# A change to a kernel

A Trainium2 kernel in raw Bass. Each change is traced through the code before it is run; then its result is given, and at the end why.

## The inputs

From the reference program:

~~~python
D_MODEL = 1024
BATCH = 1
SEQ = 128
DEPTH = 2
DEC_BATCH = 1
DEC_SEQ = 128
PAST_LEN = 128
GRID_W = 64
D_CONV = 512
N_HEADS = 8
HEAD_DIM = 64
V_DIM = 2 * HEAD_DIM
ATTN_W = N_HEADS * V_DIM
AXIS_DIM = HEAD_DIM // 2
ROPE_BASE = 10000.0
Q_BLOCK = 128
D_FF = 2816
N_EXPERTS = 8
TOP_K = 2
D_FF_EXPERT = 1408
N_DENSE = (DEPTH + 1) // 2
N_MOE = DEPTH // 2
ALPHA = (2 * DEPTH) ** 0.25
BETA = (8 * DEPTH) ** -0.25
LN_EPS = 1e-5
D_IN = 3 * D_CONV + 3 * ATTN_W + 2 * D_MODEL
IN_SPLITS = [D_CONV, 2 * D_CONV, 3 * D_CONV, 3 * D_CONV + ATTN_W, 3 * D_CONV + 2 * ATTN_W,
             3 * D_CONV + 3 * ATTN_W, 3 * D_CONV + 3 * ATTN_W + D_MODEL]
kernel_name = 'hybrid_diffusion_conv_diffattn_step'
_drawn_inputs = setup_inputs
def setup_inputs(seed: int = 0) -> dict:
    key = jax.random.key(seed)
    ks = iter(jax.random.split(key, 40))
    def nrm(shape, scale):
        return jax.random.normal(next(ks), shape, jnp.float32) * scale
    d = D_MODEL
    return {
        'x_prompt': nrm((BATCH, SEQ, d), 1.0),
        'x_sample': nrm((DEC_BATCH, DEC_SEQ, d), 1.0),
        'cache_k': nrm((DEC_BATCH, DEPTH, N_HEADS, PAST_LEN, V_DIM), 1.0),
        'cache_v': nrm((DEC_BATCH, DEPTH, N_HEADS, PAST_LEN, V_DIM), 1.0),
        'c': nrm((DEC_BATCH, d), 1.0),
        'c_ctx': nrm((d,), 1.0),
        'ln_in_g': 1.0 + nrm((d,), 0.02),
        'ln_in_b': nrm((d,), 0.02),
        'ada_w': nrm((DEPTH, d, 6 * d), 0.5 * d ** -0.5),
        'ada_b': nrm((DEPTH, 6 * d), 0.02),
        'w_in': nrm((DEPTH, d, D_IN), d ** -0.5),
        'conv_w': nrm((DEPTH, 3, D_CONV), 0.5),
        'conv_b': nrm((DEPTH, D_CONV), 0.02),
        'w_conv_out': nrm((DEPTH, D_CONV, d), D_CONV ** -0.5),
        'lam_q1': nrm((DEPTH, HEAD_DIM), 0.1),
        'lam_k1': nrm((DEPTH, HEAD_DIM), 0.1),
        'lam_q2': nrm((DEPTH, HEAD_DIM), 0.1),
        'lam_k2': nrm((DEPTH, HEAD_DIM), 0.1),
        'subln_g': 1.0 + nrm((DEPTH, V_DIM), 0.02),
        'w_attn_out': nrm((DEPTH, ATTN_W, d), ATTN_W ** -0.5),
        'w_out': nrm((DEPTH, d, d), BETA * d ** -0.5),
        'ln1_g': 1.0 + nrm((DEPTH, d), 0.02),
        'ln1_b': nrm((DEPTH, d), 0.02),
        'ln2_g': 1.0 + nrm((DEPTH, d), 0.02),
        'ln2_b': nrm((DEPTH, d), 0.02),
        'ffn_w_gate': nrm((N_DENSE, d, D_FF), d ** -0.5),
        'ffn_w_up': nrm((N_DENSE, d, D_FF), d ** -0.5),
        'ffn_w_down': nrm((N_DENSE, D_FF, d), BETA * D_FF ** -0.5),
        'moe_router': nrm((N_MOE, d, N_EXPERTS), d ** -0.5),
        'moe_w_gate': nrm((N_MOE, N_EXPERTS, d, D_FF_EXPERT), d ** -0.5),
        'moe_w_up': nrm((N_MOE, N_EXPERTS, d, D_FF_EXPERT), d ** -0.5),
        'moe_w_down': nrm((N_MOE, N_EXPERTS, D_FF_EXPERT, d), BETA * D_FF_EXPERT ** -0.5),
    }
def setup_inputs(seed=0):
    import zlib
    import numpy as np
    out = dict(_drawn_inputs(seed))
    spreads = {}
    factors = {'ln_in_b': 2.677,
     'conv_b': 31.312,
     'lam_q1': 7.013,
     'lam_k1': 8.0,
     'lam_q2': 6.765,
     'lam_k2': 8.0,
     'subln_g': 39.687,
     'ln_in_g': 2.774}
    for name, (base, spread) in spreads.items():
        noise = np.random.default_rng([zlib.crc32(name.encode()), seed]).standard_normal(out[name].shape)
        drawn = base * np.exp(spread * noise) if base else spread * noise
        out[name] = __import__('jax').numpy.asarray(drawn.astype(out[name].dtype))
    for name, factor in factors.items():
        out[name] = (out[name] * factor).astype(out[name].dtype)
    return out
~~~

## The kernel

This version passes the check below. Parts that the changes do not touch are left out, as marked.

~~~python
import math
from contextlib import ExitStack
import concourse.bass as bass
from concourse import mybir
F32 = mybir.dt.float32
F32R = mybir.dt.float32r
ALU = mybir.AluOpType
ACT = mybir.ActivationFunctionType
AX_X = mybir.AxisListType.X
P = 128
D = 1024
KD = D // P
T = 128
G = 2
DEPTH = 2
# ... lines 16 to 24 left out
COL = 512
D_IN = 6656
IN_BLOCKS = D_IN // COL
ADA_BLOCKS = 6 * D // COL
QUAD = 4
FIRST = 4
FIRST_POS = 3
GROUPS = [(i, i + 1) for i in range(FIRST)] + [(4 * i, 4 * i + 4) for i in range(1, 4)] + [(16, 18), (18, 20), (20, 22), (22, 24)]
LN_GROUP = {1: 7, 2: 8}
ROWS_AT = (0, 1, 0, 1, 0, 1, 1, 1, 1, 0, 1)
LATE = 22
# ... lines 36 to 41 left out
PARTS = 4
# ... lines 43 to 46 left out
JOBS = HEADS * G
IDLE = 8
PASSES = NE + 3
B_GB, B_GC, B_U, B_Q, B_K, B_V, B_GCONV, B_GATTN = 0, 1, 2, 3, 5, 7, 9, 11
# ... lines 51 to 54 left out
def program(nc, a, out):
    with ExitStack() as ctx:
# ... lines 57 to 72 left out
        ident = sb("ident", [P, P])
        ada_rows = sb("ada_rows", [P, 2, COL])
        ada_sums = sb("ada_sums", [P, 4, G * QUAD])
        cond = sb("cond", [P, G, KD])
        cond_st = sb("cond_st", [P, KD, 32 + G * (QUAD - 1)])
# ... lines 78 to 105 left out
        before = sb("before", [P, P])
# ... lines 107 to 117 left out
        bank = [ctx.enter_context(nc.psum_tensor(f"bank{i}", [P, COL], F32)) for i in range(8)]
# ... lines 119 to 121 left out
        flat = work[:, :, :].rearrange("p b n -> p (b n)")
        xhat_at = [flat[:, b * 1024:(b + 2) * 1024].rearrange("p (g d) -> p g d", g=G) for b in (B_GB, B_V, B_GCONV, B_V)]
        modulated = flat[:, B_Q * 1024:(B_Q + 2) * 1024].rearrange("p (g k t) -> p g k t", g=G, k=KD)
        gate_bc = [[flat[:, b * 1024:(b + 1) * 1024] for b in bs] for bs in ((B_K, B_K + 1), (B_U, B_GATTN + 1))]
        h = flat[:, B_GCONV * 1024:B_GCONV * 1024 + G * FF].rearrange("p (g f) -> p g f", g=G)
        tokens = flat[:, B_K * 1024:(B_K + 2) * 1024].rearrange("p (g d) -> p g d", g=G)
        raw_xT = tokens.rearrange("p g (k t) -> p g k t", t=T)
        slot_no = cache[:, 0, 0, :]
        last_terms = cache[:, 0, 3:3 + 2 * G, :].rearrange("p (i g) t -> p i g t", i=2)
        last_sel, last_selT = cache[:, 1, 0:G, :], cache[:, 1, G:2 * G, :]
        first_sel = cache[:, 0, 1:1 + G, :]
        x_slot, y_slot = tokens[:, 0, :], tokens[:, 1, :]
        best_y = [flat[:, b * 1024:(b + 2) * 1024].rearrange("p (g d) -> p g d", g=G) for b in (B_Q, B_V)]
        att = flat[:, B_GATTN * 1024:(B_GATTN + 2) * 1024]
        e_buf = att[:, 0:1024].rearrange("p (b s k) -> p b s k", b=2, s=2)
        p_buf = att[:, 1024:1536].rearrange("p (b k) -> p b k", b=2)
        pT_buf = att[:, 1536:2048].rearrange("p (b k) -> p b k", b=2)
        first_rows = flat[:, 12288:12288 + 3 * P]
        vec_rows, bias_rows, c_rows = (flat[:, 12288 + i * P:12288 + (i + 1) * P] for i in range(3))
        ln_gb = [flat[:, b * 1024:(b + 2) * 1024].rearrange("p (w d) -> p w d", w=2) for b in (B_GCONV, 0, 0, 0, 0)]
        rope_t = flat[:, B_U * 1024:(B_U + 1) * 1024]
        sq = lamv[:, 0:2, :].rearrange("p a d -> p (a d)")
        def blk(b, g):
            return work[:, b, g * COL:(g + 1) * COL]
        def four(b):
            return b[:, :].rearrange("p (k t) -> p k t", t=T)
        def conv_res(c):
            return work[:, B_U, c * G * T:(c + 1) * G * T].rearrange("p (g t) -> p g t", g=G)
# ... lines 150 to 158 stand in the diff
            return (bank[0], bank[1]) if pos % 2 == 0 else (bank[6], bank[7])
        def head_of(j):
            return 4 * (j // 8) + j % 4
        def lam_init(l):
            return 0.8 - 0.6 * math.exp(-0.3 * l)
        def head(b0, j):
            return work[:, b0 + j // 8, (j % 8) * VD:(j % 8 + 1) * VD]
        raw_in = [[sem(f"raw_in{i}_{u}") for u in range(2)] for i in range(SLOTS)]
        hi_done = sem("hi_done")
        lo_done = sem("lo_done")
        parts_free = sem("parts_free")
        in_out0 = sem("in_out0")
        in_out1 = sem("in_out1")
        ld_vec, ld_small, ld_lam = sem("ld_vec"), sem("ld_small"), sem("ld_lam")
        ld_x = [sem("ld_x0"), sem("ld_x1")]
        ld_first = sem("ld_first")
        early_in = [sem(f"early_in{i}") for i in range(3)]
        unit_in = [[sem(f"unit_in{i}{j}") for j in range(PARTS // 2)] for i in range(FIRST_POS)]
        rows_clear, turned_kept, first_coef, first_act, first_dve, first_hi, first_ok = (
            sem(n) for n in ("rows_clear", "turned_kept", "first_coef", "first_act", "first_dve", "first_hi", "first_ok"))
        ld_c, ld_cache, ld_ln = sem("ld_c"), sem("ld_cache"), sem("ld_ln")
        stored, kv_kept = sem("stored"), sem("kv_kept")
        ident_ok, const_ok = sem("ident_ok"), sem("const_ok")
        pool_s, dve_s, act_s = sem("pool_s"), sem("dve_s"), sem("act_s")
        c_t, silu_ok, cond_zero, ada_sum, ada_out = (
            sem(n) for n in ("c_t", "silu_ok", "cond_zero", "ada_sum", "ada_out"))
        vec_t, vec_ok = sem("vec_t"), sem("vec_ok")
# ... lines 186 to 188 left out
        xhat_t, mod_act, mod_dve, mod_hi, mod_ok = (sem(n) for n in ("xhat_t", "mod_act", "mod_dve", "mod_hi", "mod_ok"))
# ... lines 190 to 200 left out
        spare = [ada_rows[:, 0, :], ada_rows[:, 1, :], qkT[:, :, :].rearrange("p y n -> p (y n)")[:, 0:COL],
# ... lines 202 to 216 left out
        xt_t, xt_ok, mask_ok, pos_mm, plan_ok, rows_ok = (sem(n) for n in ("xt_t", "xt_ok", "mask_ok", "pos_mm", "plan_ok", "rows_ok"))
# ... lines 218 to 258 left out
        def quad_done(l, tick):
            ends = [h for h in halves_at(l, tick) if h + 1 == 2 * GROUPS[group_of(h // (2 * QUAD))][1]]
# ... lines 261 to 275 left out
        late_halves = range(2 * LATE, 2 * DEPTH * ADA_BLOCKS)
        EMPTY_AT = [Q_LAYER * SLOTS + 2 * i + 1 for i in range(len(early) + len(late_halves))]
# ... lines 278 to 312 left out
        FULL = (COL, 4)
# ... lines 314 to 325 left out
        def multiplied(eng, q, s, unit=PARTS - 1):
# ... lines 327 to 441 left out
        def _(pool):
# ... lines 443 to 449 left out
            then(pool.memset(ident[:, :], 0.0))
            then(pool.affine_select(out=ident[:, :], in_=ident[:, :], compare_op=ALU.not_equal, fill=1.0, base=0,
# ... lines 452 to 492 left out
            for l in range(DEPTH):
# ... lines 494 to 509 left out
                pool.dma_start(gate_rows[2 * l:2 * l + gates].rearrange("n g (k d) -> k n g d", d=P),
                               ada_rows[0:KD, 0, 0:gates * G * P].rearrange("k (n g d) -> k n g d", n=gates, d=P)).then_inc(gate_kept, 16)
# ... lines 512 to 528 left out
            def late_load(i):
                n, half = divmod(late_halves[i], 2)
                k = 4 // len(late_home[i])
                for at, tile in enumerate(late_home[i]):
                    r0 = (half * 4 + at * k) * P
# ... lines 534 to 540 left out
            for g in range(G):
                pool.wait_ge(xt_ok, 2 * G)
                for i in range(2):
                    pool.indirect_dma_start(x_rows, bass.IndirectOffsetOnAxis(ap=row_no[:, i, g:g + 1], axis=0),
                                            tokens[:, g, :], None).then_inc(x_sent, 16)
            pool.wait_ge(gate_row, DEPTH + 1)
            pool.dma_start(gate_rows[3].rearrange("g (k d) -> k g d", d=P),
                           ada_rows[0:KD, 0, G * P:2 * G * P].rearrange("k (g d) -> k g d", d=P)).then_inc(gate_kept, 16)
# ... lines 549 to 566 left out
        def _(act):
# ... lines 568 to 572 left out
            def hi(q, s, units=range(PARTS), kind=FULL):
                for unit in units:
                    at, n = cut(kind, unit)
                    r, half, turn = ring(q, s, unit // 2)
                    if unit % 2 == 0:
                        act.wait_ge(raw_in[r][half], turn * 16)
                    act.wait_ge(parts_free, q * (PARTS * SLOTS) + (PARTS * s + unit + 1))
                    at += half * 2 * UNIT
                    nc.scalar.activation(w_hi[:, unit, 0:n], raw[:, r, at:at + n], ACT.Copy).then_inc(hi_done, 1)
# ... lines 582 to 584 left out
            def ln_scale(n, g):
# ... lines 586 to 588 left out
                for half in range(2):
                    at = slice(half * COL, (half + 1) * COL)
                    nc.scalar.activation(xhat_at[n][:, g, at], x[:, g, at], ACT.Identity, bias=nmr[:, g:g + 1], scale=rstd[:, g:g + 1])\
                        .then_inc(xhat_ok, 1)
            def modulate(n, g, half=0):
                act.wait_ge(xhat_t, 2 * (G * n + g) + half + 1)
                for k in range(4 * half, 4 * half + 4):
                    ins = nc.scalar.activation(modulated[:, g, k, :], bank[4 * g + half][:, k % 4 * T:(k % 4 + 1) * T], ACT.Identity,
                                               bias=modB[:, n, k, g:g + 1], scale=modA[:, n, k, g:g + 1])
                ins.then_inc(mod_act, 1)
            def modulated_hi(n, g, half):
                act.wait_ge(mod_act, G * (n - 1) + g + 1)
                if half:
                    act.wait_ge(mod_dve, G * (n - 1) + g + 1)
                at = slice(4 * half, 4 * half + 4)
                nc.scalar.activation(xT_hi[:, at, g, :], modulated[:, g, at, :], ACT.Copy).then_inc(mod_hi, 1)
            def to_next(n, q):
                if n % 2:
                    nc.scalar.activation(sd[:, G:G + 1], eps_c[:, 0:1], ACT.Sqrt)
                hi(q, 0, (0,))
                ln_std(n, 0)
                ln_scale(n, 0)
                act.wait_ge(coef_ok, n)
                modulate(n, 0)
                for half in range(2):
                    modulated_hi(n, 0, half)
                hi(q, 0, (1, 2, 3))
                ln_std(n, 1)
                ada_copy(LN_GROUP[n])
                ln_scale(n, 1)
                modulate(n, 1)
                for half in range(2):
                    modulated_hi(n, 1, half)
            def raw_turned_kept(i):
                act.wait_ge(raw_t, i + 1)
                nc.scalar.activation(raw_xT[:, i // 2, i % 2 * 4:i % 2 * 4 + 4, :], four(bank[4 + i]), ACT.Copy).then_inc(raw_kept, 1)
# ... lines 625 to 631 stand in the diff
            def to_experts(n, q):
                nc.scalar.activation(sd[:, G:G + 1], eps_c[:, 0:1], ACT.Sqrt)
                hi(q, 0, (0,))
                ln_std(n, 0)
                ln_scale(n, 0)
                hi(q, 0, (1,))
                for i in range(2 * G):
                    raw_turned_kept(i)
                ln_std(n, 1)
                act.wait_ge(coef_ok, n)
                modulate(n, 0)
                ln_scale(n, 1)
                modulate(n, 1)
                token_half(0, 0)
# ... lines 646 to 654 stand in the diff
                nc.scalar.activation(rs[:, 2, :], rs[:, 2, :], ACT.Exp).then_inc(r_exp, 1)
                act.sem_inc(y_sent, 16)
            def ada_copy(i):
# ... lines 658 to 664 stand in the diff
                nc.scalar.activation(ada_rows[0:KD, 0, at], bank[0][0:KD, at], ACT.Copy).then_inc(gate_row, 1)
            def expert(q, ec, last):
                for j in range(PER_EXPERT):
                    nq, ns, n = q + (j + 1) // SLOTS, (j + 1) % SLOTS, (KINDS + [FULL])[j + 1]
                    ahead = j < PER_EXPERT - 1 or not last
                    if ahead:
                        hi(nq, ns, (0, 1), n)
                    if j in (2, 4, 6):
                        c = j // 2 - 1
                        k0, k1 = DOWN[c]
                        act.wait_ge(hT_t, ec * CHUNKS + (c + 1))
                        for g in range(G):
                            ins = nc.scalar.activation(hT_hi[:, k0:k1, g, :],
                                                       bank[2 + g][:, 0:(k1 - k0) * T].rearrange("p (k t) -> p k t", t=T),
                                                       ACT.Copy)
                        ins.then_inc(hT_hi_ok, 1)
                    if ahead:
                        hi(nq, ns, (2, 3), n)
                    if j in (0, 2, 4):
                        n = WIDE[j // 2]
                        multiplied(act, q + j // SLOTS, j % SLOTS)
                        for g in range(G):
                            ins = nc.scalar.activation(h[:, g, j // 2 * COL:j // 2 * COL + n], bank[g][:, 0:n], ACT.Silu)
                        ins.then_inc(g_silu, 1)
            def gathered(p):
                for i in range(2):
                    act.wait_ge(gx_t, p + 1)
                    nc.scalar.activation(xT_hi[:, 4 * i:4 * i + 4, 0, :], four(bank[i]), ACT.Copy).then_inc(gx_hi, 1)
            def one_pass(q, p, last, first=False):
                for j in range(PER_EXPERT):
                    nq, ns, n = q + (j + 1) // SLOTS, (j + 1) % SLOTS, (PASS_KINDS + [FULL])[j + 1]
                    ahead = j < PER_EXPERT - 1 or not last
                    if j in (5, 6, 7):
# ... lines 698 to 700 left out
                        nc.scalar.activation(hT_hi[:, k0:k1, 0, :], bank[4 + c % 2][:, 0:(k1 - k0) * T].rearrange("p (k t) -> p k t", t=T),
                                             ACT.Copy).then_inc(hT_hi_ok, 1)
                    if ahead:
                        hi(nq, ns, (0, 1), n)
                    if j == 4 and first:
                        act.wait_ge(gate_t, DEPTH + 1)
                        nc.scalar.activation(ada_rows[0:KD, 0, G * P:2 * G * P], bank[5][0:KD, 0:G * P], ACT.Copy).then_inc(gate_row, 1)
                    if j == 2 and last:
                        act.wait_ge(back_t, 1)
                        nc.scalar.activation(last_selT, bank[5][:, 0:G * P].rearrange("p (g t) -> p g t", g=G), ACT.Copy)\
# ... lines 711 to 713 left out
                    if j == 8:
# ... lines 715 to 719 left out
                        nc.scalar.activation(y_slot[:, 0:COL], bank[6][:, :], ACT.Copy).then_inc(y_ok, 1)
                    if ahead:
                        hi(nq, ns, (2, 3), n)
                    if j == 7 and last:
                        for g in range(G):
                            act.wait_ge(y_in[0][g], 16)
                            nc.scalar.activation(best_y[0][:, g, :], best_y[0][:, g, :], ACT.Copy, scale=rs[:, 3, g:g + 1])\
                                .then_inc(y_gated, 1)
                    if j == 8:
                        multiplied(act, q + j // SLOTS, j % SLOTS)
                        nc.scalar.activation(y_slot[:, COL:2 * COL], bank[7][:, :], ACT.Copy).then_inc(y_ok, 1)
# ... lines 731 to 751 left out
            at = G * (QUAD - 1)
            nc.scalar.activation(cond_st[:, :, at:at + G], cond[:, :, :].rearrange("p g k -> p k g"), ACT.Copy).then_inc(silu_ok, 1)
            def first_unit_hi(n):
# ... lines 755 to 762 left out
                nc.scalar.activation(w_hi[:, n % PARTS, :], raw[:, r, c0:c0 + UNIT], ACT.Copy).then_inc(hi_done, 1)
            def first_modulated(i):
# ... lines 765 to 767 left out
                for k in range(2 * i, 2 * i + 2):
                    ins = nc.scalar.activation(modulated[:, 0, k, :], modulated[:, 0, k, :], ACT.Identity,
                                               bias=modB[:, 0, k, 0:1], scale=modA[:, 0, k, 0:1])
                ins.then_inc(first_act, 1)
                for g, done in enumerate((first_act, first_dve)):
                    act.wait_ge(done, i + 1)
                    nc.scalar.activation(xT_hi[:, ks, g, :], modulated[:, g, ks, :], ACT.Copy).then_inc(first_hi, 1)
# ... lines 775 to 781 left out
            for l in range(DEPTH):
                q0 = turn0[l]
                def evacuated(pos, as_is=False):
# ... lines 785 to 789 left out
                    if b < B_GCONV:
                        if b == B_GB:
                            act.wait_ge(x_ok, 2 * l + 1)
                        nc.scalar.activation(blk(b, 0), banks[0][:, :], ACT.Copy).then_inc(in_out0, 1)
                    elif as_is:
                        for g, kept in enumerate((in_out0, in_out1)):
                            nc.scalar.activation(blk(b, g), banks[g][:, :], ACT.Copy).then_inc(kept, 1)
# ... lines 797 to 799 left out
                def conv_part(c):
                    act.wait_ge(conv_f, KC * l + c + 1)
                    nc.scalar.activation(hT_hi[:, c, :, :], conv_res(c), ACT.Copy).then_inc(conv_hi, 1)
                def qk_kept(j):
# ... lines 804 to 807 left out
                    nc.scalar.activation(qkT[:, j % 2, 0:n], bank[QK][:, 0:n], ACT.Copy).then_inc(j_qkT, 1)
# ... lines 809 to 823 left out
                def heads_std(half):
                    act.wait_ge(j_sq, JOBS * l + JOBS // 2 * (half + 1))
                    at = slice(JOBS // 2 * half, JOBS // 2 * (half + 1))
                    nc.scalar.activation(osd[:, at], osq[:, at], ACT.Sqrt, bias=eps_c[:, 0:1], scale=1.0 / VD).then_inc(osd_ok, 1)
                def heads_turned(some):
                    for i in some:
                        act.wait_ge(oT_t, 4 * l + i + 1)
                        k0 = 4 - 4 * (i // 2)
                        nc.scalar.activation(hT_hi[:, k0:k0 + 4, i % 2, :], four(bank[i % 2]), ACT.Copy,
                                             scale=sublng[:, l:l + 1]).then_inc(oT_hi, 1)
                def merged_turned(l, some):
                    for i in some:
                        act.wait_ge(m_t, 4 * l + i + 1)
                        nc.scalar.activation(xT_hi[:, 4 * (i // 2):4 * (i // 2) + 4, i % 2, :], four(bank[i % 2]), ACT.Copy)\
                            .then_inc(m_hi, 1)
                for tick in ticks(l):
# ... lines 840 to 844 left out
                    hi(*slot(l, pos + 1), (unit,))
# ... lines 846 to 866 left out
                hi(q0, 2, (0, 1))
                heads_turned((0, 1))
                hi(q0, 2, (2, 3))
                heads_turned((2, 3))
                hi(q0 + 1, 0)
                gates_in_rows(l)
                hi(q0 + 1, 1, (0, 1, 2))
                merged_turned(l, (0, 1))
                hi(q0 + 1, 1, (3,))
                hi(q0 + 1, 2, (0, 1))
# ... lines 877 to 879 left out
                else:
                    act.wait_ge(slot_mm, 1)
                    nc.scalar.activation(slot_no, bank[2][:, P:2 * P], ACT.Copy)
                    nc.scalar.activation(r_sums[:, :, :, :].rearrange("p w g e -> p (w g e)"), bank[2][:, 0:2 * G * NE], ACT.Copy)\
                        .then_inc(slot_ok, 1)
                hi(q0 + 1, 2, (2, 3))
# ... lines 886 to 892 left out
                else:
# ... lines 894 to 904 left out
                    nc.scalar.activation(before[:, :], ident[:, :], ACT.Copy, scale=rstd[:, 0:1]).then_inc(diag_ok, 1)
                    for half in range(2):
                        act.wait_ge(fin_mm, half + 1)
                        nc.scalar.activation(x[:, 0, half * COL:(half + 1) * COL], bank[4 + half][:, :], ACT.Copy).then_inc(fin_ok, 1)
        @block.vector
        def _(dve):
# ... lines 911 to 916 left out
            def lo(q, s, units=range(PARTS), kind=FULL):
                for unit in units:
                    at, n = cut(kind, unit)
                    r, half, _ = ring(q, s, unit // 2)
                    dve.wait_ge(hi_done, q * (PARTS * SLOTS) + (PARTS * s + unit + 1))
                    at += half * 2 * UNIT
                    V.tensor_tensor(w_lo[:, unit, 0:n], raw[:, r, at:at + n], w_hi[:, unit, 0:n].bitcast(F32),
# ... lines 924 to 934 left out
            def modulate(n, g):
                dve.wait_ge(xhat_t, 2 * (G * n + g + 1))
                for k in range(4, KD):
                    ins = V.tensor_scalar(modulated[:, g, k, :], bank[4 * g + 1][:, (k - 4) * T:(k - 3) * T],
                                          modA[:, n, k, g:g + 1], modB[:, n, k, g:g + 1], ALU.mult, ALU.add)
                ins.then_inc(mod_dve, 1)
            def modulated_rests(n, g, half):
                dve.wait_ge(mod_hi, 2 * (G * (n - 1) + g) + half + 1)
                at = slice(4 * half, 4 * half + 4)
                V.tensor_tensor(xT_lo[:, at, g, :], modulated[:, g, at, :], xT_hi[:, at, g, :].bitcast(F32), ALU.subtract)\
                    .then_inc(mod_ok, 1)
            def residual_norm(n, q):
# ... lines 947 to 951 left out
                def added(g, half):
                    at = slice(half * COL, (half + 1) * COL)
                    then(V.scalar_tensor_tensor(out=x[:, g, at], in0=x[:, g, at], scalar=ALPHA, in1=gate_bc[n % 2][g][:, at],
# ... lines 955 to 1096 left out
            def late_kept():
                i = len(GROUPS) - 1
# ... lines 1099 to 1139 left out
            def expert_residual_norm(n):
# ... lines 1141 to 1147 left out
                for g in range(G):
                    for half in range(2):
                        dve.wait_ge(back_mm, 2 * g + half + 1)
                        at = slice(half * COL, (half + 1) * COL)
                        ins = V.tensor_tensor(gate_bc[n % 2][g][:, at], bank[2 * g + half][:, :], gate_bc[n % 2][g][:, at], ALU.mult)
# ... lines 1153 to 1157 left out
                for g in range(G):
# ... lines 1159 to 1167 left out
                    for half in range(2):
                        at = slice(half * COL, (half + 1) * COL)
                        V.scalar_tensor_tensor(out=x[:, g, at], in0=x[:, g, at], scalar=rstd[:, g:g + 1], in1=ln_gb[2 * DEPTH][:, 1, at],
# ... lines 1171 to 1189 left out
            V.memset(cond_st[:, :, :], 0.0).then_inc(cond_zero, 1)
# ... lines 1191 to 1193 left out
            def ada_keep(i, cols):
                ada_summed(i, cols)
                b0, b1 = GROUPS[i]
# ... lines 1197 to 1201 left out
            def ada_summed(i, cols):
                v0, n = GROUPS[i][0] % QUAD, GROUPS[i][1] - GROUPS[i][0]
# ... lines 1204 to 1226 left out
            def first_modulated(i):
                for k in range(2 * i, 2 * i + 2):
                    ins = V.tensor_scalar(modulated[:, 1, k, :], modulated[:, 1, k, :], modA[:, 0, k, 1:2], modB[:, 0, k, 1:2],
                                          ALU.mult, ALU.add)
                ins.then_inc(first_dve, 1)
            def first_rests(i):
                ks = slice(2 * i, 2 * i + 2)
                for g in range(G):
                    dve.wait_ge(first_hi, G * i + g + 1)
                    V.tensor_tensor(xT_lo[:, ks, g, :], modulated[:, g, ks, :], xT_hi[:, ks, g, :].bitcast(F32), ALU.subtract)\
# ... lines 1237 to 1247 left out
            for half in range(2):
                at = slice(half * COL, (half + 1) * COL)
                V.tensor_scalar(xhat_at[0][:, 1, at], x[:, 1, at], rstd[:, 1:2], nmr[:, 1:2], ALU.mult, ALU.add).then_inc(xhat_ok, 1)
            dve.wait_ge(vec_t, 1)
            then(V.tensor_copy(biasT[:, :], bank[6][:, P:2 * P]))
            for g in range(G):
                for half in range(2):
                    dve.wait_ge(xhat_t, 2 * g + half + 1)
                    V.tensor_copy(modulated[:, g, 4 * half:4 * half + 4, :], four(bank[4 * g + half])).then_inc(turned_kept, 1)
# ... lines 1257 to 1293 left out
            for l in range(DEPTH):
# ... lines 1295 to 1304 left out
                def conv(c):
# ... lines 1306 to 1308 left out
                    t = bank[ADA][:, :].rearrange("p (w g t) -> p w g t", w=2, g=G)
# ... lines 1310 to 1325 left out
                def heads_scaled(half):
                    at = slice(JOBS // 2 * half, JOBS // 2 * (half + 1))
                    dve.wait_ge(osd_ok, 2 * l + half + 1)
                    then(V.reciprocal(ors[:, at], osd[:, at]))
                    o = work[:, B_Q + half, :].rearrange("p (j d) -> p j d", j=8)
                    V.tensor_tensor(o, o, ors[:, at].unsqueeze(2).to_broadcast([P, 8, VD]), ALU.mult).then_inc(on_ok, 1)
                def heads_rests(some):
                    for i in some:
                        dve.wait_ge(oT_hi, 4 * l + i + 1)
                        k0 = 4 - 4 * (i // 2)
                        at = (slice(None), slice(k0, k0 + 4), i % 2, slice(None))
                        V.scalar_tensor_tensor(out=hT_lo[at], in0=four(bank[i % 2]), scalar=sublng[:, l:l + 1],
                                               in1=hT_hi[at].bitcast(F32), op0=ALU.mult, op1=ALU.subtract).then_inc(oT_ok, 1)
# ... lines 1339 to 1436 left out
                def merged_rests(some):
                    for i in some:
                        dve.wait_ge(m_hi, 4 * l + i + 1)
                        at = (slice(None), slice(4 * (i // 2), 4 * (i // 2) + 4), i % 2, slice(None))
                        V.tensor_tensor(xT_lo[at], four(bank[i % 2]), xT_hi[at].bitcast(F32), ALU.subtract).then_inc(m_ok, 1)
# ... lines 1442 to 1477 left out
        def _(pe):
            def mm3(o, hi, lo, wh, wl, start, stop):
                pe.matmul(o, hi, wh, start=start, stop=False)
                pe.matmul(o, lo, wh, start=False, stop=False)
                return pe.matmul(o, hi, wl, start=False, stop=stop)
# ... lines 1483 to 1486 left out
            def idle_products(n, b=2):
                for i in range(n):
                    ins = pe.matmul(bank[b][:, :], idle[:, 0:P], idle[:, :], start=i == 0, stop=i == n - 1)
                return ins
            def first_block(q, outs, n, norm):
                if norm:
                    for n_half in range(2 * GROUPS[LN_GROUP[norm]][0], 2 * GROUPS[LN_GROUP[norm]][1] - 1):
                        ada_half(n_half)
                for g, o in enumerate(outs):
                    for unit in range(PARTS):
                        if unit % 2 == 0:
                            pe.wait_ge(mod_ok, 2 * (G * (norm - 1) + g) + unit // 2 + 1)
                        if norm and g == 0 and unit == 1:
                            ada_half(2 * GROUPS[LN_GROUP[norm]][1] - 1)
# ... lines 1501 to 1559 left out
            def transpose_xhat(n, g, ks=range(KD)):
                for k in ks:
                    if k % 4 == 0:
                        pe.wait_ge(xhat_ok, 2 * (G * n + g) + k // 4 + 1)
                    ins = pe.transpose(bank[4 * g + k // 4][:, (k % 4) * T:(k % 4 + 1) * T],
                                       xhat_at[n][:, g, k * P:(k + 1) * P], ident[:, :])
                    if k % 4 == 3:
                        ins.then_inc(xhat_t, 1)
            def gates_turned(l):
                pe.wait_ge(ada_kept, (FIRST + 2, FIRST + 6)[l])
                for i in range(2 - l):
                    for g in range(G):
                        ins = pe.matmul(bank[0][0:KD, (G * i + g) * P:(G * i + g + 1) * P], adaT[:, l, 2 + 3 * i, :, g], ident[:, :],
                                        start=True, stop=True)
                ins.then_inc(gate_t, 1)
            def expert(q, ec, start, last, norm):
                def transpose_h(c):
                    k0, k1 = DOWN[c]
                    pe.wait_ge(h_ok, ec * CHUNKS + (c + 1))
                    for g in range(G):
                        for k in range(k0, k1):
                            ins = pe.transpose(bank[2 + g][:, (k - k0) * T:(k - k0 + 1) * T], h[:, g, k * P:(k + 1) * P],
                                               ident[:, :])
# ... lines 1583 to 1614 left out
            def gather(p):
                pe.wait_ge(x_in, p * 16)
                for k in range(KD):
                    ins = pe.transpose(bank[k // 4][:, (k % 4) * T:(k % 4 + 1) * T], x_slot[:, k * P:(k + 1) * P], ident[:, :])
                ins.then_inc(gx_t, 1)
            def one_pass(q, p, first, last, rest=None):
                hc = (p + DENSE_PARTS) * CHUNKS
                def transpose_h(c):
                    k0, k1 = DOWN[c]
                    pe.wait_ge(h_ok, hc + (c + 1))
                    for k in range(k0, k1):
                        ins = pe.transpose(bank[4 + c % 2][:, (k - k0) * T:(k - k0 + 1) * T], h[:, 0, k * P:(k + 1) * P], ident[:, :])
                    ins.then_inc(hT_t, 1)
                for j in range(2 * CHUNKS):
# ... lines 1629 to 1640 left out
                    if j == 0 and first:
                        ada_turn(len(GROUPS) - 1, bank[4][:, :])
                    if j == 3 and first:
                        pe.wait_ge(ada_kept, len(GROUPS))
                        for g in range(G):
                            ins = pe.matmul(bank[5][0:KD, g * P:(g + 1) * P], adaT[:, 1, 5, :, g], ident[:, :], start=True, stop=True)
# ... lines 1647 to 1649 left out
                    if j == 1 and last:
                        pe.wait_ge(back_sel, 1)
                        pe.wait_ge(hT_ok, hc)
                        for g in range(G):
                            ins = pe.transpose(bank[5][:, g * P:(g + 1) * P], last_sel[:, g, :], ident[:, :])
# ... lines 1655 to 1662 left out
                    if d == 0 and not first:
                        pe.wait_ge(y_ok, p * 2)
                    row_units(q + j // SLOTS, j % SLOTS, bank[6:8], hT_hi, hT_lo, k0, k1, d == 0, d == CHUNKS - 1)
                    if d == 0:
                        transpose_h(CHUNKS - 1)
                        if not last:
                            pe.wait_ge(g_silu, hc + CHUNKS)
                            gather(p + 1)
            ACC = [bank[4:6], bank[6:8]]
            pe.sem_inc(parts_free, PARTS)
            pe.wait_ge(ident_ok, 1)
            pe.wait_ge(ld_c, 32)
            pe.transpose(bank[7][:, 0:P], c_rows, ident[:, :]).then_inc(c_t, 1)
            def ada_half(h):
                b, half = h // 2, h % 2
                v = b % QUAD
                if b < LATE:
                    r, seat_half, turn = seat(place["ada", b, half])
                    tiles = [raw[:, r, (4 * seat_half + j) * COL:(4 * seat_half + j + 1) * COL] for j in range(4)]
                    landed, count = raw_in[r][seat_half], turn * 16
                else:
                    i_late = h - 2 * LATE
                    tiles = [late_part(i_late, j) for j in range(4)]
                    landed, count = late_in[i_late], 16 * len(late_home[i_late])
                i = [b0 <= b < b1 for b0, b1 in GROUPS].index(True)
                if b == GROUPS[i][0] and half == 0 and b:
                    pe.wait_ge(ada_out, i)
# ... lines 1690 to 1696 stand in the diff
                pe.wait_ge(ada_out, i + 1)
                for c in range(4):
                    ins = pe.transpose(cols[:, c * P:(c + 1) * P], ada_rows[:, ROWS_AT[i], c * P:(c + 1) * P], ident[:, :])
                ins.then_inc(ada_cols, 1)
            def first_multiplied(n):
                pos, unit = first_unit(n)
                unit_ready(0, 0, n)
                for g, o in enumerate(in_banks(0, pos)):
                    if pos == 0:
                        pe.wait_ge(first_ok, G * unit + g + 1)
                    for k in range(2):
                        kk = 2 * unit + k
                        ins = mm3(o[:, :], xT_hi[:, kk, g, :], xT_lo[:, kk, g, :], part(w_hi, n % PARTS, k, COL),
                                  part(w_lo, n % PARTS, k, COL), kk == 0, kk == KD - 1)
                ins.then_inc(parts_free, 1)
            def first_halves(i):
                at, w = G * (QUAD - 1 - i), COL // 2
                for half in range(2):
                    tile, landed, count = first_home(i, half)
                    if i and half == 0:
                        pe.wait_ge(ada_out, i)
                    pe.wait_ge(landed, count)
                    for k in range(KD):
                        j = k % 4
                        ins = pe.matmul(bank[ADA][32 * j:32 * j + 32, half * w:(half + 1) * w], cond_st[:, k, at:at + 32],
                                        tile[:, k * w:(k + 1) * w], start=k < 4, stop=k >= 4)
                    ins.then_inc(ada_sum, 1)
            first_cols = bank[2][:, :]
            pe.wait_ge(ld_first, 48)
            pe.transpose(bank[6][:, P:2 * P], bias_rows, ident[:, :]).then_inc(vec_t, 1)
# ... lines 1727 to 1732 left out
            idle_products(16, 7)
            for n in range(FIRST_UNITS):
                pos, unit = first_unit(n)
                first_multiplied(n)
                if n == FIRST_POS:
                    pe.wait_ge(ld_vec, 16 * N_VEC)
                    pe.transpose(bank[2][:, P:2 * P], vec_rows, ident[:, :]).then_inc(vec_t, 1)
# ... lines 1740 to 1746 left out
            for l in range(DEPTH):
# ... lines 1748 to 1750 left out
                def conv_transposes(c):
                    if c == 0:
                        pe.wait_ge(gcu_ok, l + 1)
                        pe.wait_ge(ada_out, group_of(quads(l)[-1]) + 1)
                    else:
                        pe.wait_ge(conv_f, KC * l + c)
                    for i, b in enumerate((B_GB, B_GC)):
                        for g in range(G):
                            ins = pe.transpose(bank[ADA][:, (2 * i + g) * T:(2 * i + g + 1) * T],
                                               work[:, b, g * COL + c * P:g * COL + (c + 1) * P], ident[:, :])
                    ins.then_inc(conv_t, 1)
                def qk_turned(j):
# ... lines 1763 to 1773 left out
                    pe.transpose(o[:, 0:T], head(B_Q, j), ident[:, :])
                    ins = pe.transpose(o[:, T:2 * T], head(B_K, j), ident[:, :])
                    if keys(j) > T:
                        ins = pe.transpose(o[:, 2 * T:3 * T], cache[:, 0, head_of(j), :], ident[:, :])
# ... lines 1778 to 1785 left out
                def p_turned(j):
# ... lines 1787 to 1789 left out
                    for k in range(keys(j) // T):
                        ins = pe.transpose(bank[PO][:, k * T:(k + 1) * T], p_buf[:, j % 2, k * T:(k + 1) * T], ident[:, :])
# ... lines 1792 to 1802 left out
                for pos in range(FIRST_POS if l == 0 else 0, IN_BLOCKS):
# ... lines 1804 to 1811 left out
                    for unit in range(PARTS):
# ... lines 1813 to 1831 left out
                        for n_half in halves_at(l, tick):
                            ada_half(n_half)
# ... lines 1834 to 1836 left out
                def out_pair(i):
                    for h in out_halves(i) if l == 0 else ():
                        ada_half(h)
                def turn_heads(some):
                    for i in some:
                        pe.wait_ge(on_ok, 2 * l + i // 2 + 1)
                        for k in range(4):
                            ins = pe.transpose(bank[i % 2][:, k * T:(k + 1) * T], head(B_Q, 4 * i + k), ident[:, :])
                        ins.then_inc(oT_t, 1)
                def turn_merged(some):
                    for i in some:
# ... lines 1848 to 1850 left out
                        for k in range(4):
                            ins = pe.transpose(bank[i % 2][:, k * T:(k + 1) * T],
                                               work[:, B_GCONV + i // 2, (i % 2) * COL + k * P:(i % 2) * COL + (k + 1) * P], ident[:, :])
# ... lines 1854 to 1882 left out
                if l:
                    pe.wait_ge(r_coef_ok, 1)
                    for k in range(KD):
                        pe.matmul(bank[2][:, 0:2 * G * NE], all_ones[:, :], r_coef[:, k, :, :, :].rearrange("p w g e -> p (w g e)"),
                                  start=k == 0, stop=k == KD - 1)
                    pe.matmul(bank[2][:, P:2 * P], all_ones[:, :], before[:, :], start=True, stop=False)
                    pe.matmul(bank[2][:, P:2 * P], all_ones[:, :], ident[:, :], start=False, stop=True).then_inc(slot_mm, 1)
                pe.wait_ge(m_ok, 4 * l + 4)
                if l == 0:
                    ada_turn(group_of(OUT_QUAD), bank[2][:, :])
                rows_by_group(q0 + 1, 2, xT_hi, xT_lo, 4, 8)
                q0 += 2
                if l == 0:
                    transpose_xhat(1, 0)
                    for e in range(DENSE_PARTS):
                        expert(q0 + e * Q_EXPERT, e, e == 0, e == DENSE_PARTS - 1, None if e else 1)
                else:
                    def raw_turned(g, half):
                        pe.wait_ge(x_half, 2 * g + half + 1)
                        for k in range(4):
                            ins = pe.transpose(bank[4 + 2 * g + half][:, k * T:(k + 1) * T],
                                               x[:, g, (4 * half + k) * P:(4 * half + k + 1) * P], ident[:, :])
                        ins.then_inc(raw_t, 1)
                    def routed(g, half):
                        pe.wait_ge(raw_kept, 2 * g + half + 1)
                        for k in range(4 * half, 4 * half + 4):
                            ins = pe.matmul(bank[2][:, g * NE:(g + 1) * NE], raw_xT[:, g, k, :], r_coef[:, k, 0, g, :],
                                            start=k == 0, stop=k == KD - 1)
# ... lines 1911 to 1917 stand in the diff
                            for g in range(G):
                                ins = pe.matmul(bank[half][:, (k % 4) * T:(k % 4 + 1) * T], tokens[:, g, k * P:(k + 1) * P],
# ... lines 1920 to 1925 stand in the diff
                        if unit == 2:
                            pe.wait_ge(xt_ok, 2 * G)
                            selected(1).then_inc(gx_t, 1)
                    raw_turned(0, 0)
                    raw_turned(0, 1)
                    raw_turned(1, 0)
                    transpose_xhat(3, 0, range(0, 4))
                    idle_products(2, 2)
                    raw_turned(1, 1)
                    routed(0, 0)
                    routed(0, 1)
# ... lines 1937 to 1947 stand in the diff
                            ins = pe.matmul(bank[2][:, 64 + i * NE:64 + (i + 1) * NE], m[:, :], one_hot[:, g, :],
                                            start=t == 0, stop=t == len(terms) - 1)
# ... lines 1950 to 1966 stand in the diff
                    with pe.Fori(1, last_pass) as p:
                        one_pass(p * Q_EXPERT + q0, p, False, False)
                    one_pass(last_pass * Q_EXPERT + q0, last_pass, False, True)
                    for g in range(G):
                        pe.wait_ge(rows_summed, g + 1)
                        for half in range(2):
                            o = bank[2 * g + half][:, :]
                            pe.matmul(o, ident[:, :], best_y[0][:, g, half * COL:(half + 1) * COL], start=True, stop=False)
                            if g == 0:
                                pe.wait_ge(y_ok, last_pass * 2 + (half + 1))
                            pe.matmul(o, last_selT[:, g, :], y_slot[:, half * COL:(half + 1) * COL], start=False, stop=True)\
                                .then_inc(back_mm, 1)
                    pe.wait_ge(ld_ln, 32 * (2 * DEPTH + 1))
                    for half in range(2):
                        pe.matmul(bank[4 + half][:, :], all_ones[0:1, :], ln_gb[2 * DEPTH][0:1, 1, half * COL:(half + 1) * COL],
                                  start=True, stop=False)
                    idle_products(16, 6)
                    pe.wait_ge(diag_ok, 1)
                    pe.wait_ge(scaled_ok, 1)
                    for half in range(2):
                        pe.matmul(bank[4 + half][:, :], before[:, :], x[:, 0, half * COL:(half + 1) * COL], start=False, stop=True)\
                            .then_inc(fin_mm, 1)
_INS = ["x_prompt", "x_sample", "cache_k", "cache_v", "c", "c_ctx", "ln_in_g", "ln_in_b", "ada_w", "ada_b", "w_in",
        "conv_w", "conv_b", "w_conv_out", "lam_q1", "lam_k1", "lam_q2", "lam_k2", "subln_g", "w_attn_out", "w_out",
        "ln1_g", "ln1_b", "ln2_g", "ln2_b", "ffn_w_gate", "ffn_w_up", "ffn_w_down", "moe_router", "moe_w_gate",
        "moe_w_up", "moe_w_down"]
_OUTS = [(1, T, D), (1, T, D), (1, DEPTH, HEADS, T, VD), (1, DEPTH, HEADS, T, VD)]
# ... lines 1994 to 2015 left out
~~~

## The check

Each version is built for the chip and then run in the instruction-level simulator with its race detector on. The run must end, and the outputs must be finite and agree with the reference within bounds. A version can fail by a data race, a semaphore race, a deadlock, NaN or inf, wrong values, a read of memory that it has not written, or a refusal by the build. The simulator fills memory that was never written with NaN and refuses most reads of bytes that still belong to an earlier tile.

## Change 1, to the kernel above

~~~diff
--- before.py
+++ after.py
@@ -150,9 +150,13 @@
         def keys(j):
             return 2 * T if j % 8 >= 4 else T
         QK, ADA, PO = 2, 3, 5
+        TOKEN_BANKS = ((6, 4), (4, 5))
+        LATE_BANK = 7
         SCORES = (4, QK)
         def scores(i):
             return bank[SCORES[i]]
+        def ada_bank(i):
+            return LATE_BANK if i == len(GROUPS) - 1 else ADA
         def in_banks(l, pos):
             if l == 0 and pos == FIRST_POS - 1:
                 return bank[4], bank[5]
@@ -625,7 +629,7 @@
             def token_half(g, half):
                 order = 2 * half + g
                 act.wait_ge(xt_t, order + 1)
-                nc.scalar.activation(tokens[:, g, half * COL:(half + 1) * COL], bank[(6, 4)[g] + half][:, :], ACT.Copy).then_inc(xt_ok, 1)
+                nc.scalar.activation(tokens[:, g, half * COL:(half + 1) * COL], bank[TOKEN_BANKS[half][g]][:, :], ACT.Copy).then_inc(xt_ok, 1)
             def first_gathered(half):
                 act.wait_ge((sel_half, gx_t)[half], 1)
                 nc.scalar.activation(xT_hi[:, 4 * half:4 * half + 4, 0, :], four(bank[half]), ACT.Copy).then_inc(gx_hi, 1)
@@ -646,9 +650,9 @@
                 token_half(1, 0)
                 modulate(n, 0, 1)
                 first_gathered(0)
+                hi(q, 0, (2, 3))
+                token_half(0, 1)
                 ada_copy(len(GROUPS) - 1)
-                token_half(0, 1)
-                hi(q, 0, (2, 3))
                 token_half(1, 1)
                 first_gathered(1)
                 act.wait_ge(r_max, 1)
@@ -658,7 +662,7 @@
                 act.wait_ge(ada_sum, 2 * GROUPS[i][1])
                 if i >= 2:
                     act.wait_ge(ada_kept, i if ROWS_AT[i] == ROWS_AT[i - 1] else i - 1)
-                nc.scalar.activation(ada_rows[:, ROWS_AT[i], :], bank[ADA][:, :], ACT.Copy).then_inc(ada_out, 1)
+                nc.scalar.activation(ada_rows[:, ROWS_AT[i], :], bank[ada_bank(i)][:, :], ACT.Copy).then_inc(ada_out, 1)
             def gates_in_rows(l):
                 act.wait_ge(gate_t, l + 1)
                 at = slice(0, (2 - l) * G * P)
@@ -1690,7 +1694,7 @@
                 pe.wait_ge(landed, count)
                 at = G * (QUAD - 1 - v)
                 for j in range(4):
-                    ins = pe.matmul(bank[ADA][32 * j:32 * j + 32, :], cond_st[:, 4 * half + j, at:at + 32], tiles[j],
+                    ins = pe.matmul(bank[LATE_BANK if b >= LATE else ADA][32 * j:32 * j + 32, :], cond_st[:, 4 * half + j, at:at + 32], tiles[j],
                                     start=b == GROUPS[i][0] and half == 0, stop=b == GROUPS[i][1] - 1 and half == 1)
                 ins.then_inc(ada_sum, 1)
             def ada_turn(i, cols):
@@ -1911,7 +1915,7 @@
                         return ins
                     def tokens_turned(g, half):
                         for k in range(4):
-                            ins = pe.transpose(bank[(6, 4)[g] + half][:, k * T:(k + 1) * T], modulated[:, g, 4 * half + k, :], ident[:, :])
+                            ins = pe.transpose(bank[TOKEN_BANKS[half][g]][:, k * T:(k + 1) * T], modulated[:, g, 4 * half + k, :], ident[:, :])
                         ins.then_inc(xt_t, 1)
                     def selected(half):
                         for k in range(4 * half, 4 * half + 4):
@@ -1920,6 +1924,10 @@
                                                 first_sel[:, g, :], start=g == 0, stop=g == G - 1)
                         return ins
                     def second_half(unit):
+                        if unit == 0:
+                            ada_half(late_halves[3])
+                            pe.wait_ge(mod_act, G * 2 + 3)
+                            tokens_turned(0, 1)
                         if unit == 1:
                             pe.wait_ge(mod_dve, G * 2 + 1)
                             tokens_turned(1, 1)
@@ -1937,11 +1945,11 @@
                     routed(1, 0)
                     routed(1, 1).then_inc(r_col, 1)
                     transpose_xhat(3, 0, range(4, 8))
-                    ada_half(late_halves[0])
+                    idle_products(5, 3)
                     transpose_xhat(3, 1)
                     pe.wait_ge(mod_act, G * 2 + 1)
                     tokens_turned(0, 0)
-                    ada_half(late_halves[1])
+                    ada_half(late_halves[0])
                     pe.wait_ge(mask_ok, 1)
                     for i, terms in enumerate((((before, 0),), ((all_ones, 0), (before, 1)))):
                         for t, (m, g) in enumerate(terms):
@@ -1950,17 +1958,15 @@
                     ins.then_inc(pos_mm, 1)
                     pe.wait_ge(mod_act, G * 2 + 2)
                     tokens_turned(1, 0)
-                    ada_half(late_halves[2])
+                    idle_products(3, 3)
                     pe.wait_ge(xt_ok, 2)
                     pe.wait_ge(sel_ok, 1)
                     selected(0).then_inc(sel_half, 1)
                     for g in range(G):
                         ins = pe.matmul(bank[6][:, 0:NE], all_ones[:, :], one_hot[:, g, :], start=g == 0, stop=g == G - 1)
                     ins.then_inc(pos_mm, 1)
-                    ada_half(late_halves[3])
-                    pe.wait_ge(mod_act, G * 2 + 3)
-                    tokens_turned(0, 1)
-                    pe.wait_ge(ada_out, len(GROUPS))
+                    for n_half in late_halves[1:3]:
+                        ada_half(n_half)
                     one_pass(q0, 0, True, False, second_half)
                     pe.wait_ge(plan_ok, 1)
                     last_pass = pe.value_load(plan[0:1, 0:1], min_val=NE - 1, max_val=PASSES - 1)
~~~

### Trace

1. The hunks, in order.
 - New names: `TOKEN_BANKS = ((6, 4), (4, 5))`, `LATE_BANK = 7`, and `ada_bank(i)`, which gives 7 for the last group and 3 otherwise.
 - `token_half`: the ACT read goes through `TOKEN_BANKS[half][g]`. Only (g 0, half 1) moves, from bank 7 to bank 4.
 - `to_experts`: ACT order is now `hi(q, 0, (2, 3))`, `token_half(0, 1)`, `ada_copy(10)`, `token_half(1, 1)`.
 - `ada_copy`: reads `bank[ada_bank(i)]`.
 - `ada_half`: blocks 22 and 23 accumulate in bank 7.
 - `tokens_turned`: PE writes through the same table.
 - `second_half`: unit 0 gains late half 3, a wait on `mod_act`, and `tokens_turned(0, 1)`.
 - PE stream: idle products into bank 3 replace late halves 0 and 2. Half 0 takes half 1's place. Halves 1 and 2 stand just before `one_pass`. The wait `pe.wait_ge(ada_out, len(GROUPS))` goes.

2. Indices. `GROUPS` has 4 + 3 + 4 = 11 entries, and the last is (22, 24), index 10. `LATE = 22`, so `b >= LATE` and `i == 10` select the same blocks, and writer and reader agree on bank 7. `late_halves` is `range(44, 48)`; its slice `[1:3]` gives halves 45 and 46. The issue order is 44, 45, 46, 47. `start` falls on 44 and `stop` on 47, as the expressions require.

3. Who holds bank 7 when half 44 starts? `raw_turned(1, 1)` transposes into bank 4+2+1 = 7, and ACT reads it in `raw_turned_kept(3)`, raising `raw_kept` to 4. `routed(1, 1)` makes PE wait for `raw_kept` 2+1+1 = 4, and it stands before half 44 in PE's stream. Any earlier DVE reader of accumulator banks for residual norm 2 must precede `x_half` 4, awaited by `raw_turned(1, 1)`, because that x half comes from those sums. Bank 7 is free.

4. Does another PE write break the accumulation in bank 7? The Trainium skill's PSUM page says a starting matmul clears the written-bits over its whole bank in its quadrants. Between 44 and 47 the printed PE writes are these: the position products in bank 2, `tokens_turned(1, 0)` in bank 4, `idle_products(3, 3)` in bank 3, `selected(0)` in bank 0, and the `one_hot` sums in bank 6. `tokens_turned(0, 1)` used bank 7 before and now uses bank 4. Each late half's matmuls for j = 0..3 write partitions 32j to 32j+31, so the four starts of half 44 lie in separate quadrants. The sum stays whole, provided unit 0 of the first pass does not use bank 7. The only printed bank 7 destination in `one_pass` is `bank[6:8]` for the down products, which come later.

5. Read of bank 7. `ada_copy(10)` waits for `ada_sum` 2*24 = 48, reached only by half 47. It also waits for `ada_kept` 9, since `ROWS_AT[10]` is 1 and `ROWS_AT[9]` is 0. No PE write to bank 7 follows until the down products. Before those, `ada_turn(10, bank[4])` at j == 0 waits for `ada_out` 11, so ACT has finished with bank 7. The removed wait is thus covered for this bank.

6. What else did the removed wait protect? It kept the first pass out of bank 3 until ACT had copied bank 3. Bank 3 no longer holds late sums, only idle results that nothing reads. The gate banks of `one_pass` are in lines left out; if bank 3 is one, its former occupant is now PE itself, and PE matmuls complete in order.

7. Can `idle_products(5, 3)` overwrite something live? It lacks the `ada_out` 10 wait that `ada_half` had. Group 9 covers blocks 20 and 21, which hold layer 1's second-norm scale. Layer 1's `conv_transposes(0)` waits for the `ada_out` of its quads' last group before using bank 3. PE has also waited for `r_coef_ok`, and those coefficients come from the norm's modulation. DVE's reads of bank 3 in `conv` precede `conv_f`, on which the merged rows and then `m_ok` 8 depend. PE waited for `m_ok` 4*1+4 = 8 long before. Which group ends `quads(1)` is in a line left out, but both routes point to a free bank.

8. Is bank 4 free for `tokens_turned(0, 1)`? Its earlier contents are x-hat of g 1, then `tokens_turned(1, 0)`. ACT's `modulate(3, 1)` finishes at `mod_act` 6, awaited by PE before `tokens_turned(1, 0)`. ACT's `token_half(1, 0)` raises `xt_ok` to 2, and `pe.wait_ge(xt_ok, 2)` stands before `selected(0)`, ahead of `one_pass`. The source `modulated[:, 0, 4:8]` comes from `modulate(n, 0, 1)`, the third `mod_act` of norm 3: 2*2+3 = 7, which unit 0 awaits. The bank is free and the data is ready.

9. Who writes bank 4 next? `ada_turn(10, bank[4])`. It waits for `ada_out` 11, signalled by `ada_copy(10)`, which now stands after `token_half(0, 1)` on ACT. The PSUM page calls ScalarE's queue strict FIFO, so the increment of the later `ada_copy(10)`, once awaited, covers the earlier token read. Unit 2 of `second_half` gives the stronger ordering: `pe.wait_ge(xt_ok, 2 * G)` needs all four token copies, including the one reading bank 4. `ada_turn` is printed after the left-out lines that run unit 2 of j == 0. The ACT reorder and this wait both put the read first.

10. Does `xt_t` keep its meaning? ACT waits for `order + 1` with `order = 2*half + g`: (0,0) 1, (1,0) 2, (0,1) 3, (1,1) 4. PE issues (0,0), (1,0), then (0,1) at unit 0 and (1,1) at unit 1. The same sequence holds, and one engine increments.

11. Deadlock along ACT. After `first_gathered(0)`, which needs `sel_half`, `hi(q, 0, (2, 3))` needs only weights and `parts_free` from the slot before, already consumed. `token_half(0, 1)` needs `xt_t` 3 from unit 0. `ada_copy` needs half 47, also unit 0. `token_half(1, 1)` needs unit 1, and `first_gathered(1)` needs `gx_t` from unit 2. On PE's side, unit 0 needs `mod_act` 7, signalled before `first_gathered(0)`. Unit 1 needs `mod_dve` 5. Unit 2 needs `xt_ok` 4, whose producers need only units 0 and 1. Hoisting the `hi` call lets units 2 and 3 be ready without the late copy. No cycle appears.

12. Is `second_half` called with unit 0? The call is in lines left out; the parameter and its tests for 1 and 2 suggest a call per unit, but this cannot be read off. If unit 0 were skipped, `xt_ok` 4 would never come and the run would hang.

13. Late weights are read later than before. `late_in` waits still guard arrival. Two possible homes, `ada_rows` 0 and 1, are listed in `spare`: row 1 is written by `ada_copy(10)` after `ada_sum` 48, and row 0 by the gate copy at j == 4. Apart from the `qkT` piece in `spare`, the remaining homes are left out. A home reused by the routing step before half 47 would be a race, but no printed line shows one.

14. Operands. `idle_products(n, b)` already takes a bank. The late matmuls keep their shapes, with a [32, 512] fp32 output filling one bank. Token transposes are four [128, 128] blocks in one bank. The new names are bound before use.

15. Weighing. The riskiest new access is `tokens_turned(0, 1)` into bank 4, closed on the entry side by `pe.wait_ge(xt_ok, 2)` and on the exit side by unit 2's `xt_ok` 4. Bank 7 is closed by `raw_kept` 4 and by `ada_out` 11. What is left is the unseen unit 0 call and the unseen homes. The forecast is that the version passes.

Verdict before the run: it passes the check (chance of passing: 88 in 100).

### Result

The version passed the check. It also gave the right result on a Trainium2 chip.

## Why change 1 passed

A near version failed with a data race:

~~~text
PsumBankConflict: PSUM bank conflict (core 0): PE WRITE(bank0) and the earlier Activation READ(bank0) both use PSUM bank 0, partitions 0-31, and nothing orders them: the earlier instruction is Activation instruction #529 and engine PE is only synchronized with Activation instructions through #524.
Prior Instruction I-2164 : ACT Activation out=[dt.float32@work_set+3456:[[13312, 128], [1, 128]]] in=[dt.float32@bank0_set+384:[[512, 128], [1, 128]], dt.float32@modB_set+54:[[64, 128], [1, 1]], dt.float32@modA_set+54:[[64, 128], [1, 1]], 0] func=ActivationFunctionType.Identity  update:S[mod_act]++1
[cut]
~~~

From that version to this one:

~~~diff
--- before.py
+++ after.py
@@ -1946,5 +1946,5 @@
                     routed(1, 1).then_inc(r_col, 1)
                     transpose_xhat(3, 0, range(4, 8))
-                    idle_products(5, 0)
+                    idle_products(5, 3)
                     transpose_xhat(3, 1)
                     pe.wait_ge(mod_act, G * 2 + 1)
@@ -1959,5 +1959,5 @@
                     pe.wait_ge(mod_act, G * 2 + 2)
                     tokens_turned(1, 0)
-                    idle_products(3, 0)
+                    idle_products(3, 3)
                     pe.wait_ge(xt_ok, 2)
                     pe.wait_ge(sel_ok, 1)
~~~

The easiest place to break was the filler `idle_products(5, 3)`. It runs right after `transpose_xhat(3, 0, range(4, 8))` and before `pe.wait_ge(mod_act, G * 2 + 1)`. At that point banks 0 and 1 hold the transposed `xhat` of g 0. ACT's `modulate(n, 0)` may still be reading bank 0 and signals `mod_act` 5 only after its fourth column block.

The near version wrote `idle_products(5, 0)`. The message's ACT read is `bank0_set+384`, block k = 3. Its coefficients at offset 54 are 3·16 + 3·2 + 0, so n = 3, k = 3, g = 0, and it updates `mod_act`. PE was synchronized only through ACT #524, not #529. The part of the message shown does not print the PE instruction. Only the two idle calls differ between the versions, and the second one, like `selected(0)`, follows the `mod_act` waits, so the write is a product of `idle_products(5, 0)`.

Bank 3 has no pending reader there: the last group now accumulates in bank 7 through `LATE_BANK`. Earlier bank 3 work lies behind PE's waits, partly through left-out lines, and the passing run reported no race on that bank.

The message states the rule: different engines' uses of one bank must be ordered. The PSUM page of the Trainium skill agrees, per bank and quadrant. The bank 7 sum and the bank 4 token copy are ordered by `ada_out` and `xt_ok`.

The trace in hindsight. Step 7 decided it: it asked whether `idle_products(5, 3)` hits anything live and found bank 3 free. It did not note that bank 0 would have been live there, and step 15 ranked the bank 4 token transpose as riskier.

Step 7's naming of blocks 20 and 21 as the scale, and its path from `conv_f` to the merged rows, rest on left-out lines. So do the unit 0 call in step 12, unit 2's place in step 9, the consumed `parts_free` in step 11 and the late homes in step 13. The pass shows that the run ended and that the checker reported no race, so the unit 0 call and the homes raised no fault in the simulator. The separate chip run also gave the right result.

To carry over. When filler matmuls are put into a PE stream, check that the bank they overwrite has no other engine's read still pending at that point; here a `mod_act` wait placed after the filler could not protect bank 0.
